# A change to a kernel

A Trainium2 kernel in raw Bass. Each change is traced through the code before it is run; then its result is given, and at the end why.

## The inputs

From the reference program:

~~~python
D_MODEL = 1024
BATCH = 1
SEQ = 1024
DEPTH = 1
PLE_DIM = 256
MIX_WIDTH = D_MODEL
POOL_WIDTH = MIX_WIDTH // 2
POOL_WINDOWS = (2, 4, 8, 16)
N_POOL_GROUPS = len(POOL_WINDOWS)
POOL_GROUP = POOL_WIDTH // N_POOL_GROUPS
HEAD_DIM = 64
ATTN_WIDTH = MIX_WIDTH - POOL_WIDTH
N_Q_HEADS = ATTN_WIDTH // HEAD_DIM
N_KV_HEADS = 2
GQA_GROUP = N_Q_HEADS // N_KV_HEADS
KV_WIDTH = N_KV_HEADS * HEAD_DIM
IN_WIDTH = POOL_WIDTH + ATTN_WIDTH + 2 * KV_WIDTH
WINDOW = 128
BLOCK = 128
D_FF = 4 * D_MODEL
LN_EPS = 1e-5
DEEPNORM_ALPHA = (2 * DEPTH) ** 0.25
DEEPNORM_BETA = (8 * DEPTH) ** -0.25
NEG_INF = -1e30
CHUNK = 64
N_PREV_CHUNKS = 8
BAND = (N_PREV_CHUNKS + 1) * CHUNK
H_A = 8
H_B = 8
W_A = H_A * HEAD_DIM
W_B = H_B * HEAD_DIM
W_MIX = W_A + W_B
W_IN = 3 * W_MIX
REL_CLIP = 128
SB_BLOCK = 128
D_FF_2 = 2816
CONV_WIDTH = 3
N_MOD = 6
EPS = 1e-6
_drawn_inputs = setup_inputs
def setup_inputs(seed=0):
    out = dict(first_inputs(seed))
    for name, value in second_inputs(seed + 1).items():
        if name != "x":
            out[name + "_2"] = value
    return out
def setup_inputs(seed=0):
    import zlib
    import numpy as np
    out = dict(_drawn_inputs(seed))
    spreads = {}
    factors = {'attn_sinks': 8.0, 'ln1_b': 2.676, 'b_ple_gate': 8.0, 'conv_b_2': 5.569}
    for name, (base, spread) in spreads.items():
        noise = np.random.default_rng([zlib.crc32(name.encode()), seed]).standard_normal(out[name].shape)
        drawn = base * np.exp(spread * noise) if base else spread * noise
        out[name] = __import__('jax').numpy.asarray(drawn.astype(out[name].dtype))
    for name, factor in factors.items():
        out[name] = (out[name] * factor).astype(out[name].dtype)
    return out
~~~

## The kernel

This version passes the check below. Parts that the changes do not touch are left out, as marked.

~~~python
import concourse.bass as bass
from concourse import mybir
from contextlib import ExitStack
F32 = mybir.dt.float32
F32R = mybir.dt.float32r
I32 = mybir.dt.int32
ALU = mybir.AluOpType
ACT = mybir.ActivationFunctionType
ds = bass.ds
P = 128
D = 1024
S = 1024
KT = D // P
RT = S // P
HB = 512
# ... lines 16 to 39 left out
def stream_table():
    table, unit, tile, chunk, loads = {}, 0, 0, 0, [0, 0]
    for name, n, units in SEGMENTS:
        rows, at = [], list(loads)
# ... lines 44 to 58 left out
SEG = stream_table()
class Chain:
    def __init__(self, eng, sem):
        self.eng, self.sem, self.base, self.n, self.at = eng, sem, 0, 0, None
    def enter(self, i, per):
        self.base += self.n
        self.at, self.per, self.n = i, per, 0
    def leave(self, times):
        assert self.n == self.per, (self.n, self.per)
        self.base, self.at, self.n = self.base + times * self.per, None, 0
# ... lines 69 to 75 left out
def build(nc, x, p, w_in, w_pool, pool_scale, attn_sinks, w_out, ln1_g, ln1_b, w_ff1, w_ff2,
# ... lines 77 to 83 left out
    with ctx:
        ctx.enter_context(nc.allow_non_contiguous_dma("per-feature vectors go to partitions"))
        def sem(name):
            return ctx.enter_context(nc.semaphore(name))
# ... lines 88 to 94 left out
        KB = 1024
# ... lines 96 to 99 left out
        R_S = region(20 * KB)
        R_W = region(10 * KB)
# ... lines 102 to 132 left out
        st_hi = place("st_hi", [P, 2, 10, P], F32R, R_S)
        st_lo = place("st_lo", [P, 2, 10, P], F32R, R_S + 10 * KB)
        raw = place("raw", [P, 2, 10 * P], F32, R_W)
# ... lines 136 to 192 left out
        ident_r = small("ident_r", [P, P], F32R)
        drop_r = small("drop_r", [P, P], F32R)
# ... lines 195 to 227 left out
        pd = ctx.enter_context(nc.psum_tensor("pd", [P, 2, 2 * HB], F32))
# ... lines 229 to 232 left out
        raw_in = [sem("raw_in0"), sem("raw_in1")]
        split_hi = sem("split_hi")
        w_ready = sem("w_ready")
# ... lines 236 to 324 left out
        b_s = sem("b_s")
        b_keep = sem("b_keep")
        b_stick = sem("b_stick")
# ... lines 328 to 345 left out
        def row_base(name):
            return {"h1": 0, "h2": 8}[name]
        TILE = {n: SEG[n]["tile"] for n in SEG}
        CH = {n: SEG[n]["chunk"] for n in SEG}
        UN = {n: SEG[n]["unit"] for n in SEG}
        T_FF, T_UP = TILE["ffa"], TILE["upa"]
        NC2 = SEG["up"]["n"]
        order = [s_[0] for s_ in SEGMENTS]
        TPJ, n_ = {}, 0
# ... lines 355 to 361 stand in the diff
            hh, qt, c = BSTEPS[z % NB]
            nt = qt - 3 if c else min(qt + 1, 4)
            return z // NB, hh, qt, c, nt, 0 if c else qt + 1 - nt
        def half_of(z):
            pair, hh, qt = stick_step(z)[:3]
            return pair * 4 + qt // 4 * 2 + hh
        def half_ended(z):
            return half_of(z) if 0 <= z < NS and stick_step(z)[2:4] in ((3, 0), (7, 1)) else None
        JOBS1 = [("Q", 0), ("Q", 1)]
        JOBS2 = [("V", 0), ("V", 1), ("Q", 0), ("Q", 1), ("K", 0), ("K", 1), ("T", 0), ("T", 1)]
        NJ1, NJ2, NL2 = len(JOBS1), len(JOBS2), 6
        def job_plan(jobs, before, steps, total):
            work = [(e, kind, half, k) for e, (kind, half) in enumerate(jobs) if kind != "T" for k in range(KT)]
            parts = [[] for _ in range(total)]
            rest = work[before:]
            for g, w in enumerate(rest):
                parts[g * steps // len(rest)].append(w)
            for e, (kind, half) in enumerate(jobs):
                if kind == "T":
                    parts[total - 2 + half].append((e, kind, half, KT - 1))
# ... lines 382 to 389 left out
        PLAN_B = job_plan(JOBS2, 0, 21, NB)
        ALONE = [("V", 0), ("Q", 0), ("V", 1), ("Q", 1), ("K", 0), ("K", 1), ("T", 0), ("T", 1)]
# ... lines 392 to 394 left out
        def ended(part):
            return [(e, kind, half) for e, kind, half, k in part if k == KT - 1]
        def unit_of(name, i, c):
            seg = SEG[name]
            u, slot, load, t = seg["rows"][c]
            def val(per, base):
                return base if i is None else i * per + base
            if u == "M":
                j = sum(r_[0] == "M" for r_ in seg["rows"][:c])
                hi, lo = mv_hi[:, j % 4, :], mv_lo[:, j % 4, :]
                free = (m_rows, val(8, 8 * CH[name])) if j == 0 else None
                if name == "out2":
                    hi, lo = (w0_hi[:, j, :], w0_lo[:, j, :]) if j < 4 else (w1_hi[:, j - 4, :], w1_lo[:, j - 4, :])
                    free = (c0_done, 16) if j >= 4 else None
            else:
                T = TILE[name] + t
                nk = 10 if name == "gate" else 8
                hi = st_hi[:, T % 2, 0:nk, :].rearrange("p k n -> p (k n)")
                lo = st_lo[:, T % 2, 0:nk, :].rearrange("p k n -> p (k n)")
                free = (tile_done, val(seg["tiles"], T - 1))
                if (name, c) == ("in2a", 1):
                    hi, lo = (w_[:, :, :].rearrange("p k n -> p (k n)") for w_ in (wq_hi, wq_lo))
# ... lines 417 to 422 stand in the diff
        @block.sync
        def _(sp):
            w_in_t = w_in.rearrange("(k p) n -> p k n", p=P)
            ff1_t = w_ff1.rearrange("(k p) n -> p k n", p=P)
            gate_t = w_ple_gate.rearrange("(k p) n -> p k n", p=P)
            ple_t = w_ple.rearrange("(k p) n -> p k n", p=P)
            in2_t = w_in2.rearrange("(k p) n -> p k n", p=P)
            up_t = w_up.rearrange("(k p) n -> p k n", p=P)
            def raw_k(slot, a, b):
                return raw[:, slot, a * P:b * P].rearrange("p (k n) -> p k n", n=P)
            def room(name, i, c):
                g = UN[name] + c
                if i is None:
                    if g >= 2:
                        sp.wait_ge(w_ready, g - 1)
                else:
                    sp.wait_ge(w_ready, i * SEG[name]["units"] + (g - 1))
            for c, (u, slot, _, _) in enumerate(SEG["in"]["rows"]):
# ... lines 441 to 444 left out
                if c < 6:
                    col = c * P if c < 4 else 1024 + (c - 4) * P
                    sp.dma_start(raw_k(slot, 0, 8), w_in_t[:, :, col:col + P]).then_inc(raw_in[slot], 16)
                else:
                    for hh in range(2):
                        col = 512 + 64 * (c - 6) + 256 * hh
                        sp.dma_start(raw_k(slot, 0, 8)[:, :, 64 * hh:64 * hh + 64],
                                     w_in_t[:, :, col:col + 64]).then_inc(raw_in[slot], 16)
# ... lines 453 to 462 left out
            def out_unit(c):
                room("out", None, c)
                slot = SEG["out"]["rows"][c][1]
                if c < 4:
                    sp.dma_start(raw[:, slot, 0:D], w_out[c * P:(c + 1) * P, :]).then_inc(raw_in[slot], 16)
                else:
                    for hh in range(2):
                        at = HB + 64 * (c - 4) + 256 * hh
                        sp.dma_start(raw[64 * hh:64 * hh + 64, slot, 0:D], w_out[at:at + 64, :])\
                            .then_inc(raw_in[slot], 16)
# ... lines 473 to 482 left out
            def ff_units(name, i, i0):
                m, t = 0, 0 if name == "ffa" else 3
                for c, (u, slot, _, _) in enumerate(SEG[name]["rows"]):
                    room(name, None if isinstance(i, int) else i, c)
                    sp.sem_inc(loads, 1)
                    if u == "S":
                        sp.dma_start(raw_k(slot, 0, 8), ff1_t[:, :, ds((i * 4 + (4 * i0 + t)) * P, P)])\
                            .then_inc(raw_in[slot], 16)
                        t += 1
                    else:
                        sp.dma_start(raw[:, slot, 0:D], w_ff2[ds((i * 4 + (4 * i0 + m)) * P, P), :])\
                            .then_inc(raw_in[slot], 16)
# ... lines 495 to 499 left out
            with sp.Fori(0, SEG["gate"]["n"]) as i:
                for c, (u, slot, _, _) in enumerate(SEG["gate"]["rows"]):
                    room("gate", i, c)
                    sp.dma_start(raw_k(slot, 0, 8), gate_t[:, :, ds((i * 2 + c) * P, P)]).then_inc(raw_in[slot], 16)
                    sp.dma_start(raw_k(slot, 8, 10), ple_t[:, :, ds((i * 2 + c) * P, P)]).then_inc(raw_in[slot], 16)
            def in2_load(name, base, i, c):
                _, slot, _, _ = SEG[name]["rows"][c]
                room(name, i, c)
                at = (base + (c + 2) % 3 * 512) // P + c // 3
                sp.dma_start(raw_k(slot, 0, 8), in2_t[:, :, ds((i * 2 + at) * P, P)]).then_inc(raw_in[slot], 16)
# ... lines 510 to 519 left out
            for c, (u, slot, _, _) in enumerate(SEG["out2"]["rows"]):
                if c == 4:
                    sp.wait_ge(b_pv, 3 * NB)
                    sp.dma_start(rows3[:, :, :], x_mid.rearrange("(r p) n -> p r n", p=P)).then_inc(mid_in, 16)
                room("out2", None, c)
                sp.dma_start(raw[:, slot, 0:D], w_out2[c * P:(c + 1) * P, :]).then_inc(raw_in[slot], 16)
            def up_load(name, i, c, base, t, m):
                _, slot, _, _ = SEG[name]["rows"][c]
# ... lines 528 to 530 left out
                if m is None:
                    col = (at * 4 + (base + t // 2 + (t % 2) * (DFF2 // P))) * P
                    sp.dma_start(raw_k(slot, 0, 8), up_t[:, :, ds(col, P)]).then_inc(raw_in[slot], 16)
                else:
                    sp.dma_start(raw[:, slot, 0:D], w_down[ds((at * 4 + (base + m)) * P, P), :])\
                        .then_inc(raw_in[slot], 16)
# ... lines 537 to 555 left out
        def _(pool):
            def split(name, i, c):
                seg = SEG[name]
                u, slot, load, t = seg["rows"][c]
                g, size = UN[name] + c, 8 * P
                at = 0 if i is None else i
                def val(per, base):
                    return base if i is None else at * per + base
                pool.wait_ge(raw_in[slot], val(seg["per"][slot], load))
                if u == "M":
                    m = sum(r_[0] == "M" for r_ in seg["rows"][:c])
                    j, ch = m % 4, CH[name] + m // 4
                    if name == "out" and m == 0:
                        pool.wait_ge(s_done, 48)
                    if name == "out" and m >= 4:
                        if m == 4:
                            pool.wait_ge(pv_done, 64)
                        hi, lo = mw_hi[:, j, :], mw_lo[:, j, :]
                    else:
                        if j == 0 and ch > 0:
                            pool.wait_ge(m_rows, val(8, 8 * ch))
                        hi, lo = mv_hi[:, j, :], mv_lo[:, j, :]
                else:
                    T = TILE[name] + t
                    if name == "in2a" and (i, c) == (0, 2):
                        pool.wait_ge(tile_done, TILE["in2a"])
                        pool.wait_ge(ple_done, KT)
                    elif name in ("in2a", "in2b"):
                        w = T - TILE["in2a"] - 2
                        pool.wait_ge(jb_done, val(2 * NJ2, 4 * NJ1 + NJ2 * (w // 3) + 2 * (w % 3) + 2))
                    elif name == "in" and T >= 8:
                        pool.wait_ge(jb_done, NJ1 * (T - 7))
                    elif i is not None or T >= 2:
                        pool.wait_ge(tile_done, val(seg["tiles"], T - 1))
                    at_slot = (T + 1) % 2 if name in ("in2a", "in2b") else T % 2
                    hi = st_hi[:, at_slot, 0:size // P, :].rearrange("p k n -> p (k n)")
                    lo = st_lo[:, at_slot, 0:size // P, :].rearrange("p k n -> p (k n)")
                src = raw[:, slot, 0:size]
                nk = size // P
                pool.tensor_tensor(hi.rearrange("p (k n) -> p k n", n=P), src.rearrange("p (k n) -> p k n", n=P),
                                   ones[:, :].unsqueeze(1).to_broadcast([P, nk, P]), ALU.mult).then_inc(split_hi, 1)
                pool.wait_ge(split_hi, val(seg["units"], g + 1))
                pool.tensor_tensor(lo, src, hi.bitcast(F32), ALU.subtract).then_inc(w_ready, 1)
# ... lines 599 to 620 left out
            split("in", None, 0)
            split("in", None, 1)
# ... lines 623 to 630 left out
            pool.affine_select(out=bias1[:, :, :], in_=bias1[:, :, :], compare_op=ALU.is_gt, fill=-BIG,
                               base=0, pattern=[[0, 8], [1, 2 * P]], channel_multiplier=-1).then_inc(consts, 1)
            for name in ("in", "out"):
                for c in range(2 if name == "in" else 0, SEG[name]["units"]):
                    split(name, None, c)
            for c in range(2):
                split("ffa", None, c)
            pool.wait_ge(w_ready, UN["in2a"] + 2)
# ... lines 639 to 647 stand in the diff
            def passes(out_ap, a_hi, a_lo, b_hi, b_lo, start, stop, check=False):
                pe.matmul(out_ap, a_hi, b_hi, start=start, stop=False, skip_group_check=check)
                pe.matmul(out_ap, a_hi, b_lo, start=False, stop=False, skip_group_check=check)
                return pe.matmul(out_ap, a_lo, b_hi, start=False, stop=stop, skip_group_check=check)
            def transposes(name, src, kts, halves=(0, 1)):
                for half in halves:
                    for n, kt in enumerate(kts):
                        job = TPJ[name] + half * len(kts) + n
                        if job >= 4:
                            pe.wait_ge(tp_lo, job - 3)
                        for r in range(4):
                            last = pe.transpose(pt[:, job % 4, r * P:(r + 1) * P],
                                                src[:, half * 4 + r, kt * P:(kt + 1) * P], ident[:, :])
                        last.then_inc(tp_done, 1)
            def turn_job(name, half, n):
                job, src = TPJ[name] + 8 * half + n, rows3 if name == "m2" else acc
                kt = block_of(name, n)
                pe.wait_ge(tp_lo, job - 3)
                for r in range(4):
                    last = pe.transpose(pt[:, job % 4, r * P:(r + 1) * P],
                                        src[:, half * 4 + r, kt * P:(kt + 1) * P], ident[:, :])
# ... lines 669 to 690 left out
            def first_tiles(name, unit, ch):
                pe.wait_ge(w_ready, unit + 2)
# ... lines 693 to 714 left out
            def tile(i, per_u, u, per_t, t, rows=None, halves=None):
                pe.wait_ge(w_ready, i * per_u + (u + 1))
                if not isinstance(i, int) or t + per_t * i >= 2:
                    pe.wait_ge(t_free, i * per_t + (t - 1))
                if rows is not None:
                    pe.wait_ge(m_free, i * 8 + rows)
# ... lines 721 to 738 left out
            pe.wait_ge(w_ready, 1)
# ... lines 740 to 773 left out
            def jobs1(j, part):
                for e, _, half, k in part:
                    if k == 0:
                        if half == 0:
                            pe.wait_ge(w_ready, 7 + j)
# ... lines 779 to 783 left out
            def jobs2(i, q, part):
                for e, kind, half, k in part:
                    if k == 0 or kind == "T":
                        if kind != "T" and half == 0:
                            pe.wait_ge(w_ready, i * 6 + (UN["in2a"] + 3 * q + e // 2 + 1))
# ... lines 789 to 802 left out
            def soft_pair(W, prob, pT_hi, pT_lo, kv, st, i, per, pair, qk_ready, v_ready, before, beside):
                (q_hi, q_lo), (k_hi, k_lo), v = kv["q"], kv["k"], kv["v"]
                def scores(s):
                    hh, qt = s // 8, s % 8
                    n = min(qt, W - 1) + 1
                    k0 = (qt - n + 1) * P
# ... lines 809 to 827 left out
                def outputs(s):
                    hh, qt = s // 8, s % 8
                    n = min(qt, W - 1) + 1
                    if s == 0:
                        v_ready()
                        if st or pair:
                            pe.wait_ge(o_done, i * 2 + pair)
                    if s == 8:
                        pe.wait_ge(o_head, i * 2 + (pair + 1))
# ... lines 837 to 869 left out
            def scores1(g):
                j, hh, qt, n = step1(g)
# ... lines 872 to 876 left out
                b, k0 = slice(64 * hh, 64 * hh + 64), (qt + 1 - n) * P
                passes(pd[:, 1, g % 2 * HB:g % 2 * HB + n * P], q_hi[b, qt * P:(qt + 1) * P],
                       q_lo[b, qt * P:(qt + 1) * P], k_hi[b, k0:k0 + n * P],
                       k_lo[b, k0:k0 + n * P], True, True, True).then_inc(s_done, 1)
# ... lines 881 to 895 left out
            def outputs1(g):
                j, hh, qt, _ = step1(g)
# ... lines 898 to 902 left out
                if qt in (1, 4) and f:
                    pe.wait_ge(o_evac, 2 * f - (qt == 1))
# ... lines 905 to 930 left out
            def out_chunks(ch, u, hi, lo, name, tiles, second=None):
                for c in range(2):
                    pe.wait_ge(w_ready, u + 4 * c + 4)
# ... lines 934 to 972 left out
            def ff_chunk(i, last=False):
                for j in (2, 3):
                    chunk_tile("ff", i, j, 4, 4, T_FF, 8 * CH["ff"] if j < 3 else None)
                if not last:
                    chunk_tile("ff", i, 4, 4, 4, T_FF)
                    pe.wait_ge(x_used, i * 4 + (T_FF + 4))
                    pe.wait_ge(w_ready, i * 8 + (UN["ff"] + 4))
# ... lines 980 to 985 left out
                else:
                    def waits(r):
                        pe.wait_ge(t_free, i * 4 + (T_FF + 4 - r))
                        pe.wait_ge(m_free, i * 8 + (8 * CH["ff"] + r - 1))
                        if r:
                            pe.wait_ge(x_used, i * 4 + (T_FF + 3))
                            pe.wait_ge(w_ready, UN["ffb"] + 4)
# ... lines 993 to 1005 left out
            def gate_tile(c):
                slot = c % 2
                pe.wait_ge(w_ready, UN["gate"] + c + 1)
                pe.wait_ge(t_free, TILE["gate"] + c - 1)
# ... lines 1010 to 1017 left out
            def ple_tile(c):
                if c >= 2:
                    pe.wait_ge(ple_free, c)
                pe.wait_ge(w_ready, UN["gate"] + c + 1)
# ... lines 1022 to 1065 left out
            pe.wait_ge(t_free, TILE["gate"] + 7)
# ... lines 1067 to 1072 left out
            pe.wait_ge(w_ready, UN["in2a"] + 2)
            for half in range(2):
                if half:
                    pe.wait_ge(t_free, TILE["in2a"])
# ... lines 1077 to 1082 left out
            pe.wait_ge(w_ready, UN["in2a"] + 3)
# ... lines 1084 to 1087 left out
            for half in range(2):
                pe.wait_ge(jb_lo, 4 * NJ1 + 3 + half)
                for r in range(4):
                    last = pe.transpose(pd[:, 0, half * HB + r * P:half * HB + (r + 1) * P],
# ... lines 1092 to 1101 left out
                                         start=True, stop=True)
                    last.then_inc(bias_mm, 1)
            def split_up_to(i, pp, n):
                pe.wait_ge(jb_lo, i * (2 * NL2) + (4 * NJ1 + NL2 * pp + n))
            with pe.Fori(0, 2) as i:
                for pp in range(2):
                    def before():
                        jobs2(i, pp + 1, PLAN_A[0])
                        bias_flip(i, pp)
# ... lines 1111 to 1131 stand in the diff
                if z >= 2:
                    pe.wait_ge(b_ws, z - 1)
                for j in range(nt):
                    last = pe.transpose(pt[:, 2 + z % 2, j * P:(j + 1) * P], stick[:, z % 3, j * P:(j + 1) * P],
                                        ident[:, :])
                last.then_inc(b_t, 1)
            def outputs3(z):
                pair, hh, qt, c, nt, kt0 = stick_step(z)
                v = att2[pair % 2]["v"]
                if z % NB == 0:
                    pe.wait_ge(jb_lo, 4 * NJ1 + NL2 * (5 + pair))
                    if pair == 0:
                        pe.wait_ge(o_done, 8)
                if qt % 4 == c == 0 and half_of(z) >= 2:
                    pe.wait_ge(o_rows, half_of(z) - 1)
                pe.wait_ge(b_ws, z + 1)
                o = pt[:, hh, (qt % 4) * P:(qt % 4 + 1) * P]
                for j in range(nt):
                    pe.matmul(o.rearrange("p (a b) -> p a b", b=64), wt_hi[:, z % 2, j * P:(j + 1) * P],
                              v[:, kt0 + j, :, hh, :], start=j == c == 0, stop=False, skip_group_check=True)
                    last = pe.matmul(o[:, 0:64], wt_lo[:, z % 2, j * P:(j + 1) * P], v[:, kt0 + j, 0, hh, :],
                                     start=False, stop=j == nt - 1 and (c == 1 or qt < 4), skip_group_check=True)
# ... lines 1154 to 1158 left out
            def turn_mixed(b, bank):
                if b < 8:
                    half, src = b // 4, rows2[:, :, b % 4 * P:(b % 4 + 1) * P]
                else:
                    half, src = b // 4 - 2, rows2[:, :, HB + b % 4 * P:HB + (b % 4 + 1) * P]
# ... lines 1164 to 1166 left out
            def first_half_row(n):
                r, h = n // 2, n % 2
                if n == 0:
                    pe.wait_ge(w_ready, UN["out2"] + 4)
# ... lines 1171 to 1173 left out
                for j in range(4):
                    last = passes(pd[:, 0, h * HB:(h + 1) * HB], actT_hi[:, j, r * P:(r + 1) * P],
# ... lines 1176 to 1178 left out
            def beside3(s):
                if s == 72:
                    pe.wait_ge(jb_lo, 4 * NJ1 + NL2 * 8)
                    pe.wait_ge(diag_rdy, 1)
                    spread_gate(0, pd[:, 0, :])
                elif 73 <= s < 77:
                    for b in range(2 * (s - 73), 2 * (s - 72)):
# ... lines 1186 to 1189 left out
                        turn_mixed(b, pd[:, 0, b % 2 * HB:(b % 2 + 1) * HB])
                elif 77 <= s < 93:
                    first_half_row(s - 77)
                elif 93 <= s < 97:
                    b = s - 85
                    if b == 8:
                        pe.wait_ge(o_rows, 14)
                        pe.wait_ge(c0_free, 16)
                    elif b >= 10:
                        pe.wait_ge(tp_lo, TPJ["o2"] + b - 1)
# ... lines 1200 to 1213 stand in the diff
                row(r, 0, CH["out2"] + 1, actT_hi, actT_lo, 4, 4, (w1_hi, w1_lo))
            pe.sem_inc(m_rows, 8)
            pe.sem_inc(tile_done, 24)
            pe.wait_ge(m_free, 8 * CH["out2"] + 8)
            pe.wait_ge(w_ready, UN["out2"] + 8)
            pe.wait_ge(tp_lo, TPJ["o2"] + 12)
            second_row(0)
            second_row(1)
            pe.wait_ge(o_rows, 16)
            for b in range(12, 16):
# ... lines 1224 to 1234 left out
            def up_chunk(i, name, nh, first, last=False):
                at = 0 if i is None else i
                per = 0 if i is None else 8
# ... lines 1238 to 1240 left out
                if not last:
                    pe.wait_ge(x_used, at * per + ready)
                    pe.wait_ge(w_ready, at * SEG[name]["units"] + (UN[name] + nh))
# ... lines 1244 to 1247 left out
                else:
                    def waits(r):
                        pe.wait_ge(t_free, ready - r)
                        pe.wait_ge(m_free, 8 * CH[name] + r - 1)
                        if r:
                            pe.wait_ge(x_used, ready - 2)
                            pe.wait_ge(w_ready, UN[name] + nh)
# ... lines 1255 to 1263 left out
        def _(act):
# ... lines 1265 to 1272 left out
            def tp_plain(name, n, hi_of):
                for b in n:
                    job = TPJ[name] + b
                    act.wait_ge(tp_done, job + 1)
                    act.activation(hi_of(b), pt[:, job % 4, :], ACT.Copy).then_inc(tp_hi, 1)
# ... lines 1278 to 1287 left out
            def to_actT(nk, k0=0):
                def f(b):
                    half, kt = b // nk, b % nk
                    return actT_hi[:, k0 + kt, half * HB:(half + 1) * HB]
                return f
            def tile_out(i, per, t, buf, func=ACT.Copy, **kw):
                act.wait_ge(tile_done, i * per + (t + 1))
                if not isinstance(i, int) or t + per * i >= 2:
                    act.wait_ge(x_used, i * per + (t - 1))
                act.activation(buf[:, t % 2, :], pd[:, t % 2, :], func, **kw).then_inc(t_free, 1)
            tp_plain("x", range(16), to_actT(8))
            act.wait_ge(vecs, 16 * 4)
            act.activation(c_act[:, :], c_col[:, :], ACT.Sigmoid).then_inc(c_ready, 1)
            for t in range(5):
                tile_out(0, 0, t, evac_att)
                if t:
                    act.wait_ge(pool_mm, t)
# ... lines 1305 to 1310 stand in the diff
                    src = pd[:, q_slot if kind == "Q" else 0, half * HB:(half + 1) * HB]
                    cols = slice(half * HB, (half + 1) * HB)
                    if kind == "V":
                        act.activation(v_cols[:, cols], src, ACT.Copy).then_inc(jb_hi, 1)
                    elif kind == "T":
                        act.activation(kv["v"][:, 4 * half:4 * half + 4, 0, :, :],
                                       src.rearrange("p (r h c) -> p r h c", h=2, c=64), ACT.Copy).then_inc(jb_hi, 1)
                    elif kind == "Q":
                        act.activation(kv["q"][0][:, cols], src, ACT.Copy, scale=QSCALE).then_inc(jb_hi, 1)
                    else:
                        act.activation(kv["k"][0][:, cols], src, ACT.Copy).then_inc(jb_hi, 1)
            def soft_pair(prob, pT_hi, W, st, sinks, i, per, jobs):
# ... lines 1323 to 1327 left out
                def parts(s):
# ... lines 1329 to 1332 left out
                    act.activation(pT_hi[:, s % 2, 0:n], ptT[:, s_at(W, s):s_at(W, s) + n], ACT.Copy).then_inc(pt_hi_s, 1)
                def sink_exps(hh):
                    if sinks is not None:
# ... lines 1336 to 1348 left out
            def value_hi(j):
                act.wait_ge(o_evac, 4 * j + 4)
                act.activation(actT_hi[:, 4 + j, :], o1T[:, j, :], ACT.Copy).then_inc(oc_hi, 1)
            def beside1(j, s):
                if j < 3:
                    job_hi(0, NJ1 * (j + 1), att1[(j + 1) % 2], ended(PLAN1[1][s]), None)
                elif s < 8 and s % 2 == 0:
                    if s == 0:
                        act.wait_ge(jb_done, 4 * NJ1)
                    act.activation(actT_hi[:, s // 2, :], ypool[:, s // 2, :], ACT.Copy).then_inc(yp_hi, 1)
# ... lines 1359 to 1367 left out
            def parts1(g):
                qt, n = step1(g)[2:]
                f = g // 8
                act.wait_ge(pt_done, g + 1)
                if f:
                    act.wait_ge(ov_done, 7 * (f - 1) + min(qt + 1, 7))
# ... lines 1374 to 1376 left out
            def evac1(f, half):
# ... lines 1378 to 1380 left out
                act.activation(o1T[b, j, half * HB:(half + 1) * HB], pt[b, half, :], ACT.Copy).then_inc(o_evac, 1)
# ... lines 1382 to 1395 left out
            act.dma_start(row_a[:, :], spread(ln1_g, 0, D)).then_inc(gb_in, 16)
            act.dma_start(row_b[:, :], spread(ln1_b, 0, D)).then_inc(gb_in, 16)
# ... lines 1398 to 1421 left out
            def weight_hi(name, i, c):
                hi, _, src, free, landed, _ = unit_of(name, i, c)
                act.wait_ge(*landed)
                if free:
                    act.wait_ge(*free)
                act.activation(hi, src, ACT.Copy).then_inc(split_hi, 1)
# ... lines 1428 to 1460 left out
            def gate_sig(c):
                act.wait_ge(tile_done, TILE["gate"] + c + 1)
# ... lines 1463 to 1476 left out
            def back_copy(c):
                act.wait_ge(back_mm, c + 1)
                act.activation(acc[:, :, c * P:(c + 1) * P], pt[:, 2:4, :].rearrange("p a (b n) -> p (a b) n", n=P),
                               ACT.Copy).then_inc(back_cp, 1)
# ... lines 1481 to 1504 left out
            def last_sig(half):
# ... lines 1506 to 1509 left out
                else:
                    act.wait_ge(tile_done, TILE["in2a"])
                act.activation(gate_s[:, 1, c], pd[:, 1, c], ACT.Sigmoid, bias=b_gate[:, 7:8]).then_inc(sig_half, 1)
# ... lines 1513 to 1518 left out
            def last_root(half):
                act.wait_ge(sq_rows, half + 1)
                act.activation(rms[:, 4 * half:4 * half + 4], pd[:, 0, half * HB:half * HB + 4], ACT.Sqrt,
                               bias=eps[:, 1:2], scale=1.0 / D).then_inc(rms_rows, 1)
# ... lines 1523 to 1546 left out
            with act.Fori(0, 2) as i:
                for pp in range(2):
# ... lines 1549 to 1554 left out
                    for hh in range(2):
                        act.wait_ge(bias_mm, i * 4 + (2 * pp + hh + 1))
                        act.activation(bias2[:, hh, :], pt[:, 2:4, :].rearrange("p a b -> p (a b)")[:, 0:NA],
                                       ACT.Copy).then_inc(bias_cp, 1)
                    soft_pair(prob2, pT2_hi, WA, 64 + 16 * pp, None, i, 32, lambda s: jobs(PLAN_A[1][s]))
            def signs(z):
                n = stick_step(z)[4] * P
                x = pd[:, 1, z % 2 * HB:z % 2 * HB + n]
                act.wait_ge(b_s, z + 1)
# ... lines 1564 to 1568 left out
                act.activation(stick[:, z % 3, 0:n], x, ACT.Sigmoid).then_inc(b_stick, 1)
            def turned_hi(z):
# ... lines 1571 to 1574 left out
                act.activation(wt_hi[:, z % 2, 0:n], pt[:, 2 + z % 2, 0:n], ACT.Copy).then_inc(b_wh, 1)
# ... lines 1576 to 1579 left out
            def mixed_hi(b, bank):
                job, half, kt = TPJ["o2"] + b, b // 4 % 2, b // 8 * 4 + b % 4
                act.wait_ge(tp_done, job + 1)
                act.activation(actT_hi[:, kt, half * HB:(half + 1) * HB], bank, ACT.Copy).then_inc(tp_hi, 1)
            def mix_weight_hi(c):
                hi, _, src, free, landed, _ = unit_of("out2", None, c)
                act.wait_ge(*landed)
                if free:
                    act.wait_ge(*free)
                act.activation(hi, src, ACT.Copy, scale=gab[:, c:c + 1]).then_inc(split_hi, 1)
            def beside3(s):
# ... lines 1591 to 1595 left out
                if s == 73:
                    act.wait_ge(bc_mm, 1)
                    act.wait_ge(oa_sq, 8)
                    act.activation(mix_gate[:, :], pd[:, 0, :], ACT.Copy).then_inc(gb_rows, 1)
                if 70 <= s < 74:
                    mix_weight_hi(s - 70)
                if 74 <= s < 78:
                    for b in range(2 * (s - 74), 2 * (s - 73)):
                        mixed_hi(b, pd[:, 0, b % 2 * HB:(b % 2 + 1) * HB])
                if 93 <= s < 97:
                    mix_weight_hi(s - 89)
                if 94 <= s < 98:
                    mixed_hi(s - 86, pd[:, 0, s % 2 * HB:(s % 2 + 1) * HB])
            act.wait_ge(o_done, 8)
            for s in range(NS + 6):
                if s < NS:
                    signs(s)
                if 3 <= s < NS + 3:
                    turned_hi(s - 3)
# ... lines 1615 to 1620 stand in the diff
                    out_rows, o = rows3_of(g)
                    act.wait_ge(b_pv, s - 4)
                    act.activation(out_rows, o[:, :, 0:64], ACT.Copy).then_inc(o_cp, 1)
            act.sem_inc(t_free, 24)
            def ob_square(r):
                act.activation(evac[:, 0, 0:HB], rows2[:, r, HB:D], ACT.Square, accum_out=ssq[:, 8 + r:9 + r])\
                    .then_inc(ob_sq, 1)
            def ob_root(half):
                c = slice(8 + 4 * half, 12 + 4 * half)
                act.wait_ge(ob_sq, 4 * half + 4)
                act.activation(rms[:, c], ssq[:, c], ACT.Sqrt, bias=eps[:, 1:2], scale=1.0 / HB).then_inc(ob_rms, 1)
            def m2_square(r):
# ... lines 1633 to 1635 left out
                act.activation(rms[:, r:r + 1], ssq[:, r:r + 1], ACT.Sqrt, bias=eps[:, 1:2], scale=1.0 / D)\
                    .then_inc(m2_rms, 1)
            def m2_scale(r):
                act.wait_ge(m2_rinv, r + 1)
                act.activation(rows3[:, r, :], acc[:, r, :], ACT.Copy, scale=rsq_m[:, r:r + 1]).then_inc(m2_row, 1)
# ... lines 1641 to 1659 left out
            act.activation(row_b[:, :], pt[:, 0:2, :].rearrange("p a b -> p (a b)"), ACT.Copy).then_inc(gb_rows, 1)
# ... lines 1661 to 1694 left out
            act.dma_start(row_g[:, :], spread(final_g_2, 0, D)).then_inc(g_in, 16)
# ... lines 1696 to 1703 left out
        def _(dve):
            ch = Chain(dve, vchain)
            link = ch.link
            def split(hi, lo, src, sem_):
                link(dve.tensor_copy(hi, src))
                dve.tensor_tensor(lo, src, hi.bitcast(F32), ALU.subtract).then_inc(sem_, 1)
# ... lines 1710 to 1720 left out
            def T(t_, nk, k0=0):
                return lambda b: t_[:, k0 + b % nk, (b // nk) * HB:(b // nk + 1) * HB]
            tp_lo_plain("x", range(16), T(actT_hi, 8), T(actT_lo, 8))
            dve.wait_ge(vecs, 16 * 4)
            split(pwr_hi[:, :, :], pwr_lo[:, :, :], pw[:, :, :], pw_split)
            dve.wait_ge(c_ready, 1)
            dve.tensor_tensor(c_act[:, :], c_act[:, :], c_col[:, :], ALU.mult).then_inc(ada_used, 2)
            for g in range(4):
# ... lines 1729 to 1732 left out
                src, w = u, 1
                for step in range(g + 1):
                    dst = sums[:, step % 2, :]
                    link(dve.tensor_copy(dst[:, 0:w], src[:, 0:w]))
                    link(dve.tensor_tensor(dst[:, w:S], src[:, w:S], src[:, 0:S - w], ALU.add))
                    src, w = dst, 2 * w
                link(dve.tensor_tensor(src[:, 0:w], src[:, 0:w], wcount[:, 0:w], ALU.mult))
                link(dve.tensor_tensor(src[:, 0:w], src[:, 0:w], u[:, 0:w], ALU.subtract))
                link(dve.scalar_tensor_tensor(out=src[:, w:S], in0=src[:, w:S], scalar=1.0 / w, in1=u[:, w:S],
                                              op0=ALU.mult, op1=ALU.subtract))
                dve.sem_inc(x_used, 1)
                if g:
                    dve.wait_ge(pool_mm, g)
                split(d_hi[:, :], d_lo[:, :], src, d_ready)
            dve.wait_ge(t_free, 5)
            split(att1[0]["k"][0][:, :], att1[0]["k"][1][:, :], evac_att[:, 0, :], x_used)
# ... lines 1749 to 1754 stand in the diff
                        continue
                    dve.wait_ge(jb_hi, i * (2 * NJ2) + (n + e + 1))
                    src = pd[:, q_slot if kind == "Q" else 0, half * HB:(half + 1) * HB]
                    cols = slice(half * HB, (half + 1) * HB)
                    if kind == "Q":
                        hi, lo = kv["q"]
                        dve.scalar_tensor_tensor(out=lo[:, cols], in0=src, scalar=QSCALE, in1=hi[:, cols].bitcast(F32),
                                                 op0=ALU.mult, op1=ALU.subtract).then_inc(jb_lo, 1)
                    elif kind == "K":
                        hi, lo = kv["k"]
                        dve.tensor_tensor(lo[:, cols], src, hi[:, cols].bitcast(F32), ALU.subtract).then_inc(jb_lo, 1)
                    else:
                        v = kv["v"][:, 4 * half:4 * half + 4, :, :, :]
                        dve.tensor_tensor(v[:, :, 1, :, :], src.rearrange("p (r h c) -> p r h c", h=2, c=64),
                                          v[:, :, 0, :, :].bitcast(F32), ALU.subtract).then_inc(jb_lo, 1)
            def soft_pair(prob, pT_hi, pT_lo, W, bias_ap, st, sinks, o_out, i, per, jobs):
                def top(s):
# ... lines 1772 to 1776 left out
                    link(dve.tensor_tensor_reduce(out=prob[:, s % 2, 0:n], in0=pd[:, 1, s_at(W, s):s_at(W, s) + n],
# ... lines 1778 to 1780 left out
                    if sinks is None:
# ... lines 1782 to 1787 left out
                def low(s):
                    n = (min(s % 8, W - 1) + 1) * P
                    dve.wait_ge(pt_hi_s, i * per + (st + s + 1))
                    dve.tensor_tensor(pT_lo[:, s % 2, 0:n], ptT[:, s_at(W, s):s_at(W, s) + n], pT_hi[:, s % 2, 0:n].bitcast(F32),
                                      ALU.subtract).then_inc(pt_lo_s, 1)
# ... lines 1793 to 1818 left out
            def value_lo(j):
                dve.wait_ge(oc_hi, j + 1)
                dve.tensor_tensor(actT_lo[:, 4 + j, :], o1T[:, j, :], actT_hi[:, 4 + j, :].bitcast(F32),
                                  ALU.subtract).then_inc(oc_lo, 1)
            def beside1(j, s):
                if j < 3:
                    job_lo(0, NJ1 * (j + 1), att1[(j + 1) % 2], ended(PLAN1[1][s]), None)
                elif s < 8 and s % 2 == 0:
                    g = s // 2
                    dve.wait_ge(yp_hi, g + 1)
                    dve.tensor_tensor(actT_lo[:, g, :], ypool[:, g, :], actT_hi[:, g, :].bitcast(F32),
                                      ALU.subtract).then_inc(yp_lo, 1)
                elif s in (8, 10, 12):
                    value_lo((s - 8) // 2)
            def top1(g):
                j, hh, qt, n = step1(g)
# ... lines 1835 to 1852 left out
            def low1(g):
                qt, n = step1(g)[2:]
                dve.wait_ge(pt_hi_s, g + 1)
                c0 = (2 * qt + 1 - n) * P
                dve.tensor_tensor(pT1_lo[:, c0:c0 + n * P], pt[:, 2 + g % 2, 0:n * P],
                                  pT1_hi[:, c0:c0 + n * P].bitcast(F32), ALU.subtract).then_inc(pt_lo_s, 1)
# ... lines 1859 to 1884 left out
            def turned_lo(name, bs):
                for b in bs:
                    job, kt = TPJ[name] + b, b % 8
                    c = slice(b // 8 * HB, (b // 8 + 1) * HB)
                    if b % 2:
                        odd[0] += 1
                        dve.wait_ge(tp_odd, odd[0])
                        dve.tensor_tensor(actT_lo[:, kt, c], turned_f[:, b % 4, :], actT_hi[:, kt, c].bitcast(F32),
                                          ALU.subtract).then_inc(tp_lo, 1)
# ... lines 1894 to 1931 left out
            def weight_lo(name, i, c):
                hi, lo, src, _, _, n = unit_of(name, i, c)
                dve.wait_ge(split_hi, n)
                dve.tensor_tensor(lo, src, hi.bitcast(F32), ALU.subtract).then_inc(w_ready, 1)
# ... lines 1936 to 1992 left out
            def gate_sum(c):
                dve.wait_ge(t_free, TILE["gate"] + c + 1)
# ... lines 1995 to 2074 left out
            def tails(z):
                pair, hh, qt, c, nt, kt0 = stick_step(z)
# ... lines 2077 to 2082 left out
                dve.wait_ge(b_stick, z + 1)
                dve.tensor_tensor(w, w, tail[:, f % 2, c1 - n + 1:c1 + 1], ALU.mult).then_inc(b_w, 1)
            def turned_lo3(z):
                n = stick_step(z)[4] * P
                dve.wait_ge(b_wh, z + 1)
                dve.tensor_tensor(wt_lo[:, z % 2, 0:n], pt[:, 2 + z % 2, 0:n], wt_hi[:, z % 2, 0:n].bitcast(F32),
                                  ALU.subtract).then_inc(b_ws, 1)
# ... lines 2090 to 2105 left out
            def mix_weight_lo(c):
                hi, lo, src, _, _, n = unit_of("out2", None, c)
                dve.wait_ge(split_hi, n)
                dve.scalar_tensor_tensor(out=lo, in0=src, scalar=gab[:, c:c + 1], in1=hi.bitcast(F32),
                                         op0=ALU.mult, op1=ALU.subtract).then_inc(w_ready, 1)
# ... lines 2111 to 2120 left out
            def beside3(s):
# ... lines 2122 to 2131 left out
                if 74 <= s < 78:
                    for b in range(2 * (s - 74), 2 * (s - 73)):
                        mixed_lo(b, pd[:, 0, b % 2 * HB:(b % 2 + 1) * HB])
# ... lines 2135 to 2140 left out
                if 94 <= s < 98:
                    mixed_lo(s - 86, pd[:, 0, s % 2 * HB:(s % 2 + 1) * HB])
            link(dve.memset(tail[:, :, S:S + 1], 1.0))
            for s in range(NS + 7):
                if 1 <= s <= NS:
                    tails(s - 1)
                if 3 <= s < NS + 3:
                    turned_lo3(s - 3)
                if 1 <= s <= 3 * NB:
                    job_lo(0, 4 * NJ1 + NJ2 * (5 + (s - 1) // NB), att2[((s - 1) // NB + 1) % 2],
                           ended(PLAN_B[1][(s - 1) % NB]), 5 + (s - 1) // NB)
                beside3(s)
                g = half_ended(s - 6)
                if g is not None:
# ... lines 2155 to 2160 stand in the diff
                sem_wait()
                dve.wait_ge(m_free, mf)
                link(dve.tensor_tensor(gt[:, :], pdr(r), row_gate[:, :], ALU.mult))
                dve.tensor_tensor(acc[:, r, :], acc[:, r, :], gt[:, :], ALU.add).then_inc(m_free, 1)
            def second_sum(r):
                done = 8 * (CH["out2"] + 1) + r
                dve.wait_ge(m_rows, done + 1)
                dve.wait_ge(m_free, done)
# ... lines 2169 to 2177 left out
            def m2_low(bs):
                for b in bs:
                    job, kt = TPJ["m2"] + b, block_of("m2", b)
                    c = slice(b // 8 * HB, (b // 8 + 1) * HB)
                    if b % 2:
                        odd[0] += 1
                        dve.wait_ge(tp_odd, odd[0])
                        dve.tensor_tensor(actT_lo[:, kt, c], turned_f[:, b % 4, :], actT_hi[:, kt, c].bitcast(F32),
                                          ALU.subtract).then_inc(tp_lo, 1)
# ... lines 2187 to 2290 left out
~~~

## The check

Each version is built for the chip and then run in the instruction-level simulator with its race detector on. The run must end, and the outputs must be finite and agree with the reference within bounds. A version can fail by a data race, a semaphore race, a deadlock, NaN or inf, wrong values, a read of memory that it has not written, or a refusal by the build. The simulator fills memory that was never written with NaN and refuses most reads of bytes that still belong to an earlier tile. The race detector takes semaphore waits and drains, with what follows from them, as order. Queue order serves between TensorE's matmuls and transposes, except in the row-tile case below; on another engine it does not order a compute instruction's write after an earlier compute instruction's read, whatever the distance. It also counts as data races, when nothing orders them, two engines on one PSUM bank and 32-partition quadrant, reads included; two matmuls from different row tiles of one tiling mode into one bank and quadrant; and two Pool instructions in which different Q7 cores both read or both write the same 16 partitions, the cores being counted from each operand's start partition. A wait on an engine's compute instruction covers its earlier compute instructions. Most reads of SBUF or PSUM bytes last written under another tensor's name are refused, padding included.

## Change 1, to the kernel above

~~~diff
--- before.py
+++ after.py
@@ -355,7 +355,7 @@
         for name, k in (("x", 16), ("h1", 16), ("h2", 16), ("p", 4), ("o2", 16), ("m2", 16)):
             TPJ[name] = n_
             n_ += k
-        BSTEPS = [(hh, qt, c) for qt in range(8) for hh in range(2) for c in range(1 + (qt > 3))]
+        BSTEPS = [(hh, qt, c) for qt in range(8) for c in range(1 + (qt > 3)) for hh in range(2)]
         NB = len(BSTEPS)
         NS = 4 * NB
         def stick_step(z):
@@ -417,6 +417,14 @@
                     free = None
             return (hi, lo, raw[:, slot, 0:10 * P if name == "gate" else D], free, (raw_in[slot], val(seg["per"][slot], load)),
                     val(seg["units"], UN[name] + c + 1))
+        def stick_unit(u):
+            slot, at = (UN["in2a"] + u) % 2, (TILE["in2a"] + u + 1) % 2
+            hi, lo = (w_[:, at, 0:8, :].rearrange("p k n -> p (k n)") for w_ in (st_hi, st_lo))
+            landed = SEG["in2a"]["rows"][u % 6][2] + u // 6 * 48
+            return hi, lo, raw[:, slot, 0:D], (raw_in[slot], landed), UN["in2a"] + u + 1
+        def next_unit(q, e):
+            u = {1: 3 * q + 2, 3: 3 * q + 3, 5: 3 * q + 4}[e]
+            return u if 17 <= u < 24 else None
         def block_of(name, n):
             return (n + 4) % 8 if name == "m2" else n % 8
         block = ctx.enter_context(nc.Block())
@@ -639,9 +647,8 @@
             for i in range(SEG["in2a"]["n"]):
                 for c in range(2 if i == 0 else 0, SEG["in2a"]["units"]):
                     split("in2a", i, c)
-            with pool.Fori(0, SEG["in2b"]["n"]) as i:
-                for c in range(SEG["in2b"]["units"]):
-                    split("in2b", i, c)
+            for c in range(5):
+                split("in2b", 0, c)
         @block.tensor
         def _(pe):
             pe.wait_ge(base_consts, 1)
@@ -1111,21 +1118,26 @@
                     soft_pair(WA, prob2, pT2_hi, pT2_lo, att2[pp], 64 + 16 * pp, i, 32, 4 + pp,
                               lambda: split_up_to(i, pp, 4), lambda: split_up_to(i, pp, 6),
                               before, lambda s: jobs2(i, pp + 1, PLAN_A[1][s]))
-            def scores3(z):
-                pair, hh, qt, c, nt, kt0 = stick_step(z)
+            def scores3(z0):
+                pair, _, qt, c, nt, kt0 = stick_step(z0)
                 (q_hi, q_lo), (k_hi, k_lo) = att2[pair % 2]["q"], att2[pair % 2]["k"]
-                if z >= 2:
-                    pe.wait_ge(b_stick, z - 1)
-                if z % NB == 0:
+                if z0:
+                    pe.wait_ge(b_stick, z0)
+                if z0 % NB == 0:
                     pe.wait_ge(jb_lo, 4 * NJ1 + NL2 * (4 + pair) + 4)
-                b, k0 = slice(64 * hh, 64 * hh + 64), kt0 * P
-                o = pd[:, 1, z % 2 * HB:z % 2 * HB + nt * P]
-                last = passes(o, q_hi[b, qt * P:(qt + 1) * P], q_lo[b, qt * P:(qt + 1) * P],
-                              k_hi[b, k0:k0 + nt * P], k_lo[b, k0:k0 + nt * P], True, c == 1, True)
+                k0 = kt0 * P
+                o = [pd[:, 1, hh * HB:hh * HB + nt * P] for hh in range(2)]
+                for n, (q, k) in enumerate(((q_hi, k_hi), (q_hi, k_lo), (q_lo, k_hi))):
+                    for hh in range(2):
+                        b = slice(64 * hh, 64 * hh + 64)
+                        last = pe.matmul(o[hh], q[b, qt * P:(qt + 1) * P], k[b, k0:k0 + nt * P], start=n == 0,
+                                         stop=n == 2 and c == 1, skip_group_check=True)
+                        if n == 2 and c == 1:
+                            last.then_inc(b_s, 1)
                 if c == 0:
-                    last = pe.matmul(o[:, (nt - 1) * P:nt * P], ident_r[:, :], drop_r[:, :], start=False, stop=True,
-                                     skip_group_check=True)
-                last.then_inc(b_s, 1)
+                    for hh in range(2):
+                        pe.matmul(o[hh][:, (nt - 1) * P:nt * P], ident_r[:, :], drop_r[:, :], start=False, stop=True,
+                                  skip_group_check=True).then_inc(b_s, 1)
             def turn3(z):
                 nt = stick_step(z)[4]
                 pe.wait_ge(b_w, z + 1)
@@ -1200,14 +1212,14 @@
                     turn_mixed(b, pd[:, 0, b % 2 * HB:(b % 2 + 1) * HB])
             scores3(0)
             for s in range(NS + 4):
-                if s + 1 < NS:
-                    scores3(s + 1)
                 if s >= 4:
                     outputs3(s - 4)
                 if s < 3 * NB:
                     jobs2(0, 5 + s // NB, PLAN_B[1][s % NB])
                 else:
                     beside3(s)
+                if s and s % 2 == 0 and s < NS:
+                    scores3(s)
                 if 2 <= s < NS + 2:
                     turn3(s - 2)
             def second_row(r):
@@ -1305,6 +1317,15 @@
                     act.activation(ypool[:, t - 1, :], pt[:, 0:2, :].rearrange("p a b -> p (a b)"), ACT.Copy,
                                    scale=pscale[:, t - 1:t]).then_inc(pool_out, 1)
             tile_out(0, 0, 5, evac_att)
+            def stick_weight_hi(ends, q):
+                for e, kind, half in ends:
+                    u = next_unit(q, e) if kind != "T" and half else None
+                    if u is not None:
+                        hi, _, src, landed, _ = stick_unit(u)
+                        act.wait_ge(*landed)
+                        if u == 17:
+                            act.wait_ge(w_ready, UN["in2a"] + 17)
+                        act.activation(hi, src, ACT.Copy).then_inc(split_hi, 1)
             def job_hi(i, n, kv, ends, q, q_slot=0):
                 for e, kind, half in ends:
                     act.wait_ge(jb_done, i * (2 * NJ2) + (n + e + 1))
@@ -1615,6 +1636,7 @@
                 if 1 <= s <= 3 * NB:
                     job_hi(0, 4 * NJ1 + NJ2 * (5 + (s - 1) // NB), att2[((s - 1) // NB + 1) % 2],
                            ended(PLAN_B[1][(s - 1) % NB]), 5 + (s - 1) // NB)
+                    stick_weight_hi(ended(PLAN_B[1][(s - 1) % NB]), 5 + (s - 1) // NB)
                 beside3(s)
                 g = half_ended(s - 5)
                 if g is not None:
@@ -1749,6 +1771,13 @@
             dve.wait_ge(v_done, 1)
             split(att1[0]["v"][:, :, 0, :, :], att1[0]["v"][:, :, 1, :, :],
                   ptT.rearrange("p (r h c) -> p r h c", h=2, c=64), x_used)
+            def stick_weight_lo(ends, q):
+                for e, kind, half in ends:
+                    u = next_unit(q, e) if kind != "T" and half else None
+                    if u is not None:
+                        hi, lo, src, _, n = stick_unit(u)
+                        dve.wait_ge(split_hi, n)
+                        dve.tensor_tensor(lo, src, hi.bitcast(F32), ALU.subtract).then_inc(w_ready, 1)
             def job_lo(i, n, kv, ends, q, q_slot=0):
                 for e, kind, half in ends:
                     if kind == "V":
@@ -2155,6 +2184,8 @@
                     out_rows, o = rows3_of(g)
                     dve.wait_ge(o_cp, g + 1)
                     dve.tensor_tensor(out_rows, out_rows, o[:, :, 64:P], ALU.add).then_inc(o_rows, 1)
+                if 1 <= s <= 3 * NB:
+                    stick_weight_lo(ended(PLAN_B[1][(s - 1) % NB]), 5 + (s - 1) // NB)
             dve.sem_inc(x_used, 24)
             dve.sem_inc(m_free, 8)
             def gated_row(r, row_gate, gt, mf, sem_wait):
~~~

### Trace

1. The diff, hunk by hunk.
- `BSTEPS`: order inside one qt goes from (hh, c) to (c, hh). NB stays 4·2 + 4·4 = 24, NS = 96.
- `stick_unit`, `next_unit`: name raw slot, st_hi/st_lo slot, landing count and unit number of units 17 to 23.
- Pool: the `in2b` Fori is replaced by five `split("in2b", 0, c)`.
- `scores3(z0)`: two steps at once into both banks of `pd[:, 1]`; waits on b_stick and jb_lo, increments b_s twice.
- PE loop: `scores3(s + 1)` at the head of every trip becomes `scores3(s)` on even s, after `outputs3` and `jobs2`/`beside3`.
- ACT `stick_weight_hi` and its call after `job_hi`: raw to st_hi, split_hi.
- DVE `stick_weight_lo` and its call at the end of the trip: raw minus st_hi to st_lo, w_ready.

2. Step numbers. For qt < 4: z = 2qt + hh. For qt = 4: z = 8 is (hh 0, c 0), 9 is (1, c 0), 10 is (0, c 1), 11 is (1, c 1). The last, qt = 7: z = 20, 21, 22, 23. So z % 2 = hh everywhere, and `o[hh]` at `hh * HB` agrees with the reader `pd[:, 1, z % 2 * HB:...]` in `signs`. Half ends: z = 6 and 7 by (3, 0), z = 22 and 23 by (7, 1). Their order is still halves 0, 1, 2, 3, so `o_rows` counts stay ordered. This closes on `half_of`.

3. `scores3` operands. The two hh matmuls use partitions 0-63 and 64-127, two row tiles. Do they meet in one bank? `o[0]` covers fp32 columns 0-511 and `o[1]` columns 512-1023 of `pd[:, 1]`, which are separate 2 KiB banks. The Trainium skill (PSUM) clears bits per bank and quadrant, so the two `start` flags are independent. `b_stick >= z0` covers both earlier readers: z0 = 2 needs signs of 0 and 1 done, count 2. The `ident_r` matmuls follow on the same queue and contract all 128 rows. Each z still has one b_s increment: 2 per call, 96 in all. Closed by those counts.

4. Weight units. `next_unit`: q = 5 gives 17, 18, 19; q = 6 gives 20, 21, 22; q = 7 gives 23, then 24 and 26 rejected by `17 <= u < 24` (e = 3 gives 24, e = 5 gives 25, to be exact). Pool covers units 0 to 11 if `in2a` has two trips, and 12 to 16 by the five splits, so 17 to 23 are covered once. The lines with n are left out, but `u // 6 * 48` and `17` fit 6 units a trip.
Slot: unit 3q+2 takes the slot of 3q, whose V jobs are e = 0, 1; `job_hi` has waited for `jb_done` of e = 1 just before. Unit 17: the V half 1 finish is work item 15, part 15·21 // 48 = 6, ACT trip s = 7; K needs it from item 32, part 14. No stall arises there. The mixture of Pool and ACT on split_hi at the join is ordered by `act.wait_ge(w_ready, UN["in2a"] + 17)`.

5. PE loop order. At trip s the new PE does `outputs3(s - 4)`, jobs, `scores3(s)` if even, `turn3(s - 2)`. ACT trip s opens with `signs(s)`, `act.wait_ge(b_s, z + 1)`, then `turned_hi(s - 3)`. DVE trip s: `tails(s - 1)`, `turned_lo3(s - 3)`, `job_lo`, `beside3`, then the o_rows increment for `half_ended(s - 6)`.
First trips: `scores3(0)` sets b_s 2, so ACT passes s = 0 and 1. PE s = 2: no outputs yet; `scores3(2)` waits b_stick 2, met; b_s becomes 4. PE s = 4: `outputs3(0)` waits b_ws 1, given by DVE `turned_lo3(0)` at DVE s = 3, which waits b_wh 1 from ACT s = 3 after signs(3), b_s 4. Met. Generally `outputs3(s-4)` needs ACT and DVE at s-1 only, and even s has b_s = s by then. So this part advances.

6. Now the extra wait in `outputs3`: `if qt % 4 == c == 0 and half_of(z) >= 2: pe.wait_ge(o_rows, half_of(z) - 1)`. First z it hits: z = 8 (pair 0, hh 0, qt 4, c 0), half_of = 2, wait o_rows ≥ 1. PE runs it at s = 12. Who gives o_rows 1? DVE with `half_ended(s - 6)` = `half_ended(6)`: step 6 is (hh 0, qt 3, c 0), so g = 0, at DVE s = 12, at that trip's end.
Does DVE s = 12 reach that line without PE s = 12? `tails(11)` needs signs of 11, and b_s stood at 12 after `scores3(10)` at PE s = 10; fine. `turned_lo3(9)` waits `b_wh, 10`. The tenth b_wh comes from `turned_hi(9)`, ACT s = 12. Before it in that trip stands `signs(12)`, waiting `b_s, 13`.
b_s 13 comes only from `scores3(12)`, which PE issues at s = 12 after `outputs3(8)`.

7. The cycle: PE `outputs3(8)` waits o_rows 1; DVE holds o_rows behind `turned_lo3(9)`, waiting b_wh 10; ACT holds `turned_hi(9)` behind `signs(12)`, waiting b_s 13; PE holds `scores3(12)` behind `outputs3(8)`.
Can o_rows reach 1 otherwise? The totals say no: four pairs by four halves is 16, and PE later waits for exactly `o_rows, 16`. Can b_s reach 13 earlier? Calls at z0 = 0, 2, ..., 10 give 12. Can `turned_hi(9)` come earlier? ACT calls it at s = 12 under `3 <= s < NS + 3`, after `signs`. The left-out lines of these helpers sit after, or add to, the waits quoted.
In the earlier code `scores3(s + 1)` = `scores3(13)` headed PE trip 12, so b_s was already at 14 when `outputs3(8)` waited. That slack is what the move removed.

8. Same question later. Half 4 at z = 24, PE s = 28, needs o_rows 3; half 2 ends at z = 22, hence DVE s = 28: the same cycle recurs. It is met first at s = 12.

9. Weighing. The riskiest data accesses (st slot reuse, paired banks) close on `jb_done` and `b_stick`. The cycle of step 7 consists of printed waits and in-order engine streams, and holds on every schedule. No earlier race or bad value was found in the printed lines. The forecast is a stop in the stick loop at trip 12, with PE, ACT and DVE waiting on each other.

Verdict before the run: it deadlocks (chance of passing: 4 in 100).

### Result

The version deadlocked.

~~~text
DeadlockException: Deadlock detected!
simulate(): machine quiescent with 8 timeline(s) still parked — deadlock:
  Core 0: PE waits for DVE, DVE waits for ACT, ACT waits for PE.
  The program has branches, so an instruction said to be still to come may never run.
  Core 0: PE is stuck at I-6058 (EventSemaphore, just before kernel.py:1162): o_rows (Sem113) is 0 and must be >= 1. DVE I-15189 (TensorTensor, kernel.py:2186) would add 1, but comes 1 instruction after I-15187, where DVE is stuck; 15 more instructions would add to it.
  Core 0: DVE is stuck at I-15187 (TensorTensor, kernel.py:2117): b_wh (Sem207) is 9 and must be >= 10. ACT I-11602 (Activation, kernel.py:1596) would add 1, but comes 4 instructions after I-11596, where ACT is stuck; 86 more instructions would add to it.
  Core 0: ACT is stuck at I-11596 (EventSemaphore, just before kernel.py:1587): b_s (Sem202) is 12 and must be >= 13. PE I-6080 (Matmult, kernel.py:1139) would add 1, but comes 21 instructions after I-6058, where PE is stuck; 83 more instructions would add to it.
  Core 0: PL is stuck at I-16941 (EventSemaphore, just after kernel.py:606): barrier_Pool_Activation_PE_DVE_SP_gather (Sem96) is 0 and must be >= 4. ACT I-16932 (Drain, just after kernel.py:1723) would add 1, but comes 721 instructions after I-11596, where ACT is stuck; 3 more instructions would add to it.
  ... the rest is left out
~~~

## Trying a fix

Step 7 has this cycle: I-6058 is `outputs3(8)` (o_rows 0), I-15187 `turned_lo3(9)` (b_wh 9), I-11596 `signs(12)` (b_s 12). `beside3(72)` would stick likewise on jb_lo, so moving the paired `scores3(s)` first beats advancing DVE's o_rows.

~~~diff
--- before.py
+++ after.py
@@ -1213,4 +1213,6 @@
             scores3(0)
             for s in range(NS + 4):
+                if s and s % 2 == 0 and s < NS:
+                    scores3(s)
                 if s >= 4:
                     outputs3(s - 4)
@@ -1219,6 +1221,4 @@
                 else:
                     beside3(s)
-                if s and s % 2 == 0 and s < NS:
-                    scores3(s)
                 if 2 <= s < NS + 2:
                     turn3(s - 2)
~~~

At the head of trip s, b_s reaches s + 2 on even s and stands at s + 1 on odd s, so `signs(s)` and the rest of ACT and DVE trip s can proceed. The wait b_stick ≥ s needs only `signs(s - 1)`. The trip 12 and trip 72 cycles both open. What may remain hidden is the left-out tail buffering under the new step order, and the weight units 17 to 23. The odds favour a pass. Chance of passing: 80 in 100.

The patched version passed the check.

The run confirms, in the simulator and not on a chip, that issuing the paired `scores3(s)` ahead of `outputs3` opens the cycles. The patch cures the fault and adds no wait. It gives up only the change's place for `scores3` after `outputs3` and the jobs. The trips 28 and 72 are mended by the same line. The try's doubt about tail buffering rested on left-out lines; the check found no fault there.

## Why change 1 failed

The deciding rule comes from the code: an engine cannot reach an increment that stands behind its own unmet wait. Before the change, `scores3(s + 1)` stood ahead of the trip's conditional waits, so those waits never held back the scores that ACT needed for the same trip. A chip would hang too: the Trainium skill (Debugging Trainium Hangs) lists unsatisfiable semaphore waits as a cause.

The trace in hindsight. The forecast was right, by the real cause, and steps 6 and 7 decided it. Step 5's general line that `outputs3(s-4)` needs ACT and DVE at s-1 only is too wide: the `o_rows` wait of step 6 needs DVE's trip s.

Step 4 first says "then 24 and 26 rejected"; `3 * q + 4` at q = 7 is 25, as its own parenthesis corrects. Step 4 also says that Pool covers units 0 to 11. The printed loop skips units 0 and 1 by `range(2 if i == 0 else 0, ...)`, so with two trips it splits units 2 to 11, and the first two are made ready elsewhere. The conclusion on units 17 to 23 does not depend on it.

Step 8's recurrence at s = 28 follows from the code, but was not run, since the run stopped at 12; the trace did not look on to the `jb_lo` wait of trip 72. Step 4's two `in2a` trips and landing counts rest on left-out lines; step 7's remark on the unprinted helper lines is a guess. The patched version keeps the paired `scores3` body and the weight units unchanged, so those doubts close for the simulator.

To carry over. When a producer call in an in-order engine loop is moved later or made to serve two steps, recount at each wait ahead of it, conditional or not, how far the other engines can run, and check that the wait's increment does not need the moved call.
